# A change to a kernel

A Trainium2 kernel in raw Bass. Each change is traced through the code before it is run; then its result is given, and at the end why.

## The inputs

From the reference program:

~~~python
D_MODEL = 2048
BATCH = 1
SEQ = 256
DEPTH = 1
CHUNK = 64
EPS = 1e-6
MIX_WIDTH = D_MODEL
RET_HEAD_DIM = 128
RET_WIDTH = MIX_WIDTH // 2
RET_HEADS = RET_WIDTH // RET_HEAD_DIM
ROPE_BASE = 10000.0
SWA_HEAD_DIM = 64
SWA_WIDTH = MIX_WIDTH - RET_WIDTH
SWA_HEADS = SWA_WIDTH // SWA_HEAD_DIM
SWA_GQA_RATIO = 8
SWA_KV_HEADS = SWA_HEADS // SWA_GQA_RATIO
SWA_WINDOW = 128
WINDOW_CHUNKS = SWA_WINDOW // CHUNK
RET_COLS = 4 * RET_WIDTH
SWA_Q_COLS = SWA_HEADS * SWA_HEAD_DIM
SWA_KV_COLS = SWA_KV_HEADS * SWA_HEAD_DIM
SWA_COLS = SWA_Q_COLS + 2 * SWA_KV_COLS
IN_COLS = RET_COLS + SWA_COLS
D_FF = ((8 * D_MODEL // 3 + 255) // 256) * 256
CONV_WIDTH = 3
NEG_INF = -1e30
kernel_name = "hybrid_retention_swa_sink_convglu"
_drawn_inputs = setup_inputs
def setup_inputs(seed: int = 0) -> dict:
    key = jax.random.key(seed)
    ks = jax.random.split(key, 13)
    f32 = jnp.float32
    nrm = lambda k, shape: jax.random.normal(k, shape, f32)
    return {
        "x": nrm(ks[0], (BATCH, SEQ, D_MODEL)),
        "ln1": 1.0 + 0.02 * nrm(ks[1], (DEPTH, D_MODEL)),
        "w_in": nrm(ks[2], (DEPTH, D_MODEL, IN_COLS)) * D_MODEL ** -0.5,
        "b_swa": 0.02 * nrm(ks[3], (DEPTH, SWA_COLS)),
        "ret_gn": 1.0 + 0.02 * nrm(ks[4], (DEPTH, RET_WIDTH)),
        "sinks": nrm(ks[5], (DEPTH, SWA_HEADS)),
        "w_out": nrm(ks[6], (DEPTH, MIX_WIDTH, D_MODEL)) * MIX_WIDTH ** -0.5,
        "ln2": 1.0 + 0.02 * nrm(ks[7], (DEPTH, D_MODEL)),
        "w_ffn_in": nrm(ks[8], (DEPTH, D_MODEL, 2 * D_FF)) * D_MODEL ** -0.5,
        "conv_w": nrm(ks[9], (DEPTH, CONV_WIDTH, D_FF)) * CONV_WIDTH ** -0.5,
        "conv_b": 0.02 * nrm(ks[10], (DEPTH, D_FF)),
        "w_ffn_out": nrm(ks[11], (DEPTH, D_FF, D_MODEL)) * D_FF ** -0.5,
        "ln_f": 1.0 + 0.02 * nrm(ks[12], (D_MODEL,)),
    }
def setup_inputs(seed=0):
    import zlib
    import numpy as np
    out = dict(_drawn_inputs(seed))
    spreads = {}
    factors = {'ln1': 2.961,
     'b_swa': 12.85,
     'ret_gn': 6.66,
     'sinks': 64.0,
     'ln2': 10.507,
     'conv_b': 14.99,
     'ln_f': 8.467}
    for name, (base, spread) in spreads.items():
        noise = np.random.default_rng([zlib.crc32(name.encode()), seed]).standard_normal(out[name].shape)
        drawn = base * np.exp(spread * noise) if base else spread * noise
        out[name] = __import__('jax').numpy.asarray(drawn.astype(out[name].dtype))
    for name, factor in factors.items():
        out[name] = (out[name] * factor).astype(out[name].dtype)
    return out
~~~

## The kernel

This version passes the check below. Parts that the changes do not touch are left out, as marked.

~~~python
from contextlib import ExitStack
import numpy as np
import concourse.bass as bass
from concourse import mybir
F32 = mybir.dt.float32
F32R = mybir.dt.float32r
BF16 = mybir.dt.bfloat16
I32 = mybir.dt.int32
ALU = mybir.AluOpType
ACT = mybir.ActivationFunctionType
AX_X = mybir.AxisListType.X
P = 128
D_MODEL = 2048
SEQ = 256
TOK = SEQ // P
KT = D_MODEL // P
COLS = 512
EPS = 1e-6
# ... lines 19 to 31 left out
GROUPS = D_FF // COLS
FT = COLS // P
BLOCKS = D_MODEL // COLS
# ... lines 35 to 46 left out
FFN_TILE = OUT_TILE + 8 * BLOCKS
GROUP_TILES = 16
DOWN_TILE = FFN_TILE + GROUP_TILES * GROUPS
FFT = D_FF // P
TILES = DOWN_TILE + 2 * FFT
PAIR_RING = 3
DOWN_PAIRS = FFT // 2
LAST_PAIR = 2 * DOWN_PAIRS - 1
S_PAIRS = list(range(3, 18, 2))
# ... lines 56 to 62 stand in the diff
C_GN = C_LN2 + KT
C_QB = C_GN + RET_HEADS
C_CB = C_QB + PAIRS
C_W01 = C_CB + D_FF // P
C_W2 = C_W01 + 2 * (D_FF // P)
N_COLS = C_W2 + D_FF // P
COL_SETS = [(C_LN1, C_LN2), (C_LN2, C_W01), (C_W01, C_W2), (C_W2, N_COLS)]
# ... lines 70 to 76 stand in the diff
TURN_AFTER = {17: 0, 19: 1, 26: 2}
def is_seven(pair):
    return pair % DOWN_PAIRS in S_SLOT
def sevens_before(pair):
    return sum(is_seven(p) for p in range(pair))
def is_head_tile(n):
    return HEAD_TILE <= n < OUT_TILE
def landed_value(n):
    return 16 * sum(2 if is_head_tile(m) else 1 for m in range(n % RAW, n + 1, RAW))
def build(nc, x, ln1, w_in, b_swa, ret_gn, sinks, w_out, ln2, w_ffn_in, conv_w, conv_b, w_ffn_out,
          ln_f, ident_in, rope_in, mask_in, decay_in, y):
    x_v = x.rearrange("b (t p) d -> (b p) t d", p=P)
    y_v = y.rearrange("b (t p) d -> (b p) t d", p=P)
# ... lines 90 to 92 left out
    w_ffn_in_v = w_ffn_in.rearrange("l (t p) n -> (l p) t n", p=P)
    w_ffn_out_v = w_ffn_out.rearrange("l (t p) n -> (l p) t n", p=P)
    b_swa_row = b_swa.rearrange("l n -> (l n)")
    with ExitStack() as ctx:
        def sb(name, shape, dt=F32, scope=ctx):
            return scope.enter_context(nc.sbuf_tensor(name, shape, dt))
        def sem(name):
            return ctx.enter_context(nc.semaphore(name))
# ... lines 101 to 111 stand in the diff
        w_lo = sb("w_lo", [P, SPLIT, 2 * COLS], F32R)
        part1 = ctx.enter_context(ExitStack())
        def s1(name, shape, dt=F32):
            return sb(name, shape, dt, part1)
        h_both = s1("h_both", [P, KT, 2, SEQ], F32R)
        h_hi, h_lo = h_both[:, :, 0, :], h_both[:, :, 1, :]
        mix_hi = s1("mix_hi", [P, KT, SEQ], F32R)
        mix_lo = s1("mix_lo", [P, KT, SEQ], F32R)
# ... lines 120 to 159 left out
        w_hi_third = sb("w_hi_third", [P, 2, 2 * COLS], F32R)
# ... lines 161 to 163 left out
        last_squares = sb("last_squares", [P, 2, SEQ])
        under_h = sb("under_h", [P, COLS])
        over_g = ctx.enter_context(ExitStack())
        y_tok = sb("y_tok", [P, TOK, D_MODEL], scope=over_g)
        lnf_row = sb("lnf_row", [P, D_MODEL], scope=over_g)
# ... lines 169 to 174 left out
        u_sum = sb("u_sum", [P, COLS], scope=over_sums)
# ... lines 176 to 182 left out
        def pair_hi(r):
            return (w_hi[:, 0:2, :], w_hi[:, 2:4, :], w_hi_third[:])[r % PAIR_RING]
        def pair_lo(r):
            return (w_lo[:, 0:2, :], w_lo[:, 2:4, :], w_lo_third[:])[r % PAIR_RING]
# ... lines 187 to 189 left out
        def part_hi(r):
            return (g_hi[:, 0], g_hi[:, 1], g_hi_third[:])[r % PAIR_RING]
        def part_lo(r):
            return (g_lo[:, 0], g_lo[:, 1], g_lo_third[:])[r % PAIR_RING]
# ... lines 194 to 198 left out
        acc0, acc1, bank_s, bank_tr = (ctx.enter_context(nc.psum_tensor(name, [P, 2, COLS], F32))
# ... lines 200 to 203 left out
        a_banks, b_banks = (acc0, bank_s), (acc1, bank_tr)
# ... lines 205 to 207 left out
        tile_used = sem("tile_used")
# ... lines 209 to 212 left out
        x_landed = [sem(f"x_landed{c}") for c in range(BLOCKS)]
# ... lines 214 to 229 left out
        sumsq_ready = sem("sumsq_ready")
# ... lines 231 to 284 left out
        sq_sum_ready = sem("sq_sum_ready")
        rest_ready = sem("rest_ready")
# ... lines 287 to 295 left out
        g_ready = sem("g_ready")
        g_hi_ready = sem("g_hi_ready")
        g_lo_ready = sem("g_lo_ready")
        g_sums_ready = sem("g_sums_ready")
        t_sum_ready = sem("t_sum_ready")
        t_hi_ready = sem("t_hi_ready")
        t_lo_ready = sem("t_lo_ready")
        u_ready = sem("u_ready")
# ... lines 304 to 309 stand in the diff
        y_stored = sem("y_stored")
        block = ctx.enter_context(nc.Block())
        @block.sync
        def _(sp):
            def free_raw(n):
                if not isinstance(n, int) or n >= RAW:
                    sp.wait_ge(lo_ready, n - RAW + 1)
            def load(n, slot, source):
# ... lines 318 to 328 left out
            def load_q(n):
                b, k = divmod(n - Q_TILE, 8)
# ... lines 331 to 339 left out
            def load_down_static(m):
                n = DOWN_TILE + m - RAW
                if n >= DOWN_TILE and is_seven((n - DOWN_TILE) // 2):
                    sp.wait_ge(t_sum_ready, 4 * sevens_before((n - DOWN_TILE) // 2 + 1))
                load_down(DOWN_TILE + m, (DOWN_TILE + m) % RAW, m % FFT, m // FFT)
            def load_half(half, x_sem, kv_sem):
                own, w = slice(half * SEQ, (half + 1) * SEQ), slice(half * COLS, (half + 1) * COLS)
                sp.dma_start(x_res[:, :, own], x_v[:, :, own]).then_inc(x_sem, 16)
# ... lines 348 to 351 left out
            for c in range(1, BLOCKS):
                own = slice(c * COLS, (c + 1) * COLS)
                sp.dma_start(x_res[:, :, own], x_v[:, :, own]).then_inc(x_landed[c], 16)
# ... lines 355 to 377 left out
                    load_up(f * GROUP_TILES + (n + k), (n + k) % RAW, k, f * COLS + COLS)
                for k in range(8):
                    load_up(f * GROUP_TILES + (n + 8 + k), (n + 8 + k) % RAW, k, f * COLS + (COLS + D_FF))
            for m in range(16):
                load_down_static(m)
            for m in range(16, 2 * FFT):
                load_down_static(m)
                if m == 2 * (DOWN_PAIRS + 14) + 1:
# ... lines 386 to 392 stand in the diff
        @block.tensor
        def _(pe):
            mm, turn = nc.tensor.matmul, nc.tensor.transpose
            def three_pass(out, lhs_hi, lhs_lo, rhs_hi, rhs_lo, first, last):
                mm(out, lhs_hi, rhs_hi, start=first, stop=False, skip_group_check=True)
                mm(out, lhs_hi, rhs_lo, start=False, stop=False, skip_group_check=True)
                return mm(out, lhs_lo, rhs_hi, start=False, stop=last, skip_group_check=True)
            def half_tile(t, slot, banks, act_hi, act_lo, row_blocks, first, last):
                width = 2 * COLS // len(row_blocks)
                for q, kt in enumerate(row_blocks):
                    own, w = slice(t * P, (t + 1) * P), slice(q * width, (q + 1) * width)
                    ins = three_pass(banks[t][:, 0:width], act_hi[:, kt, own], act_lo[:, kt, own],
# ... lines 405 to 407 left out
            def tile(n, slot, banks, act_hi, act_lo, row_blocks, first, last):
                pe.wait_ge(lo_ready, n + 1)
                half_tile(0, slot, banks, act_hi, act_lo, row_blocks, first, last)
                half_tile(1, slot, banks, act_hi, act_lo, row_blocks, first, last).then_inc(tile_used, 1)
            def x_turn(g, before):
                if g >= 4:
                    pe.wait_ge(h_lo_ready, before + g - 3)
                for q in range(2):
                    for t in range(TOK):
                        c = (2 * g + q) * P
                        ins = turn(turn_banks[g % 4][:, (2 * q + t) * P:(2 * q + t + 1) * P],
                                   x_res[:, t, c:c + P], ident[:])
                ins.then_inc(h_turned, 1)
            def cols_turn(i, bank):
                c0, c1 = COL_SETS[i]
                return turn(bank[:, c0:c1], rows[0:c1 - c0, i, :], ident[0:c1 - c0, 0:c1 - c0])
# ... lines 424 to 426 left out
            def kv_half(m, half):
# ... lines 428 to 432 left out
                for t in range(TOK):
                    own = slice(t * P, (t + 1) * P)
                    for q in (2 * half, 2 * half + 1):
                        kt, w = 4 * m + q, slice(q * KV_COLS, (q + 1) * KV_COLS)
                        ins = three_pass(acc[1][t][:, 0:KV_COLS], h_hi[:, kt, own], h_lo[:, kt, own],
                                         w_hi[:, m, w], w_lo[:, m, w], kt == 0, kt == KT - 1)
                if half == 1:
                    ins.then_inc(tile_used, 1)
# ... lines 441 to 467 left out
            def up_tile(n, slot, banks, k):
# ... lines 469 to 488 left out
                ins.then_inc(tile_used, 1)
# ... lines 490 to 616 left out
            def down_part(r, half, t, c, banks, first, last):
                own, block = slice(c * COLS, (c + 1) * COLS), 2 * half + t
                return three_pass(banks[c][:, t, :], part_hi(r)[:, block, :], part_lo(r)[:, block, :],
                                  pair_hi(r)[:, half, own], pair_lo(r)[:, half, own], first, last)
            def eight_products(r, banks, first=False, last=False):
                pe.wait_ge(g_lo_ready, r + 1)
                for half in range(2):
                    pe.wait_ge(lo_ready, DOWN_TILE + 2 * r + (half + 1 if r < 2 else 2))
                    for t in range(TOK):
                        for c in range(2):
                            ins = down_part(r, half, t, c, banks, first and half == 0, last and half == 1)
                    ins.then_inc(tile_used, 1)
            def seven_products(r, banks, others, first, last):
                hi_g, lo_g, hi_b, lo_b = part_hi(r), part_lo(r), pair_hi(r), pair_lo(r)
                left, right = slice(0, COLS), slice(COLS, 2 * COLS)
                def product(out, block, rhs_hi, rhs_lo, starts, stops):
                    return three_pass(out, hi_g[:, block, :], lo_g[:, block, :], rhs_hi, rhs_lo, starts, stops)
                pe.wait_ge(g_lo_ready, r + 1)
                pe.wait_ge(lo_ready, DOWN_TILE + 2 * r + 2)
                product(others[0][:, 0, :], 0, hi_b[:, 0, left], lo_b[:, 0, left], first, last)
                product(banks[0][:, 0, :], 2, hi_b[:, 1, left], lo_b[:, 1, left], False, False)
                product(banks[1][:, 0, :], 6, hi_b[:, 1, right], lo_b[:, 1, right], False, False)
                product(others[0][:, 1, :], 1, hi_b[:, 0, right], lo_b[:, 0, right], first, last)
                pe.wait_ge(t_lo_ready, sevens_before(r) + 1)
                product(others[1][:, 1, :], 5, t_hi[:, 0, :], t_lo[:, 0, :], first, last)
                product(others[1][:, 0, :], 4, t_hi[:, 1, :], t_lo[:, 1, :], first, last)
                product(banks[0][:, 1, :], 3, t_hi[:, 2, :], t_lo[:, 2, :], False, False).then_inc(tile_used, 2)
            def down_pair(r, banks, others):
                p = r % DOWN_PAIRS
                if is_seven(r):
                    seven_products(r, banks, others, p == S_PAIRS[0], p == S_PAIRS[-1])
                else:
                    eight_products(r, banks, p == 0, p == DOWN_PAIRS - 1)
            for k in range(8):
                pe.wait_ge(h_lo_ready, KT // 2 + max(k + 1, 6))
                up_tile(FFN_TILE + k, (FFN_TILE + k) % SPLIT, a_banks, k)
# ... lines 653 to 661 left out
            for k in range(8):
                up_tile(FFN_TILE + 8 + k, (FFN_TILE + 8 + k) % SPLIT, b_banks, k)
            with pe.Fori(0, GROUPS - 1) as f:
                n = FFN_TILE + GROUP_TILES
                up_group(f + 1, f * GROUP_TILES + n, n % SPLIT)
            pe.wait_ge(a_sum_ready, GROUPS * 2)
            for r in range(DOWN_PAIRS):
                if r == S_PAIRS[0]:
# ... lines 670 to 689 stand in the diff
            run = nc.scalar.activation
            def hi(n, turn=0, tiles=0, landings=0):
                if n >= TILES:
                    return
                act.wait_ge(raw_landed[n % RAW], turn * landings + landed_value(n))
                if n >= SPLIT:
                    act.wait_ge(tile_used, turn * tiles + (n - SPLIT + 1))
                run(w_hi[:, n % SPLIT, :], raw[:, n % RAW, :], ACT.Copy).then_inc(hi_ready, 1)
            def hi_half(m, half):
# ... lines 699 to 702 left out
                own = slice(half * COLS, (half + 1) * COLS)
                run(w_hi[:, m, own], raw[:, m, own], ACT.Copy).then_inc((half_hi_ready, hi_ready)[half], 1)
            def turned_hi(g, column, count):
                act.wait_ge(h_turned, count)
                for q in range(2):
                    kt = 2 * g + q
                    ins = run(h_hi[:, kt, :], turn_banks[g % 4][:, q * SEQ:(q + 1) * SEQ], ACT.Copy,
                              scale=cols[:, column + kt:column + kt + 1])
                ins.then_inc(h_hi_ready, 1)
            def to_sbuf(parity, last_tile, ready):
                act.wait_ge(tile_used, last_tile + 1)
                for t in range(TOK):
                    run(proj[:, parity, t, :, :], acc[parity][t][:].rearrange("p (g n) -> p g n", g=4),
                        ACT.Copy, scale=rstd[:, t:t + 1]).then_inc(ready, 1)
# ... lines 717 to 719 left out
            run(gate_t[:, 0, 0:1], ret_p[:, 0:1], ACT.Copy)
# ... lines 721 to 727 left out
            for t in range(TOK):
                hi(SPLIT + 1 + t)
                if t:
                    act.wait_ge(sumsq_ready, t)
                run(x_squares, x_res[:, t, :], ACT.Square, accum_out=sumsq[:, t, 0:1]).then_inc(sumsq_ready, 1)
            for n in range(SPLIT + 1 + TOK, Q_TILE + 12):
                hi(n)
            def q_copy(b):
                act.wait_ge(tile_used, Q_TILE + 8 * (b + 1))
# ... lines 737 to 749 left out
            def tanh_gate(s, j):
                act.wait_ge(head_in_sbuf, s * TOK + TOK)
                run(gate_t[:], proj[:, j, :, 3, :], ACT.Tanh, scale=0.5).then_inc(gate_t_ready, 1)
            def exp_scores(s):
                act.wait_ge(sink_in_ready, s + 1)
                for c in range(4):
                    b, a = divmod(c, 2)
                    keys = slice(b * WINDOW, (b + 1) * WINDOW)
                    run(probs[:, a, keys], probs[:, a, keys], ACT.Exp, bias=neg_max[:, c:c + 1],
                        accum_out=p_sum[:, c:c + 1]).then_inc(probs_ready, 1)
                run(sink_e[:], sink_in[:], ACT.Exp).then_inc(probs_ready, 1)
# ... lines 761 to 767 left out
            def qk_out(s):
                act.wait_ge(qk_turned, s + 1)
                run(qk_t[:], bank_t[:].rearrange("p (w n) -> p w n", w=2), ACT.Copy).then_inc(qk_t_ready, 1)
            def probs_out(s):
                act.wait_ge(probs_turned, s + 1)
                run(p_t[:], bank_s0[:].rearrange("p (a b n) -> p a b n", a=2, b=2), ACT.Copy).then_inc(p_t_ready, 1)
# ... lines 774 to 804 left out
            def square_sum(b, t, added, count, before):
                act.wait_ge(added, count)
                act.wait_ge(sumsq_ready, before)
                run(squares, x_res[:, t, b * COLS:(b + 1) * COLS].rearrange("p (a n) -> p a n", a=2),
                    ACT.Square, accum_out=sumsq[:, t, b:b + 1]).then_inc(sumsq_ready, 1)
            def last_square_sum(c, t, i):
                act.wait_ge(ffn_added, i + 1)
                act.wait_ge(sumsq_ready, TOK + TOK * BLOCKS + i)
                run(last_squares[:], x_res[:, t, c * COLS:(c + 1) * COLS].rearrange("p (a n) -> p a n", a=2),
                    ACT.Square, accum_out=sumsq[:, t, c:c + 1]).then_inc(sumsq_ready, 1)
# ... lines 815 to 825 left out
            def half_copy(banks, group, half, ready):
# ... lines 827 to 829 left out
                run(sums[:, own, :], banks[half][:, :, SEQ:2 * SEQ], ACT.Copy).then_inc(ready, 1)
# ... lines 831 to 842 left out
            def g_round(r):
                if r >= PAIR_RING:
                    act.wait_ge(tile_used, DOWN_TILE + 2 * (r - PAIR_RING + 1))
# ... lines 846 to 851 left out
            def hi_pair(r):
                for n in (DOWN_TILE + 2 * r, DOWN_TILE + 2 * r + 1):
                    act.wait_ge(raw_landed[n % RAW], landed_value(n))
                act.wait_ge(tile_used, DOWN_TILE + 2 * max(0, r - PAIR_RING + 1))
# ... lines 856 to 858 left out
                run(pair_hi(r), pair_raw(r), ACT.Copy).then_inc(hi_ready, 2)
                if is_seven(r):
                    if k:
                        before = max(p for p in range(r) if is_seven(p))
                        act.wait_ge(tile_used, DOWN_TILE + 2 * (before + 1))
                    act.wait_ge(t_sum_ready, 4 * k + 4)
                    run(t_hi[:], t_sum[:], ACT.Copy).then_inc(t_hi_ready, 1)
            def b_copies(group, tiles_before):
                act.wait_ge(tile_used, tiles_before)
                for half in range(2):
                    half_copy(b_banks, group, half, b_copied)
            def up_group(group, n, turn, last=False):
                for k in range(GROUP_TILES):
                    if k == 0:
                        b_copies(group - 1, turn * GROUP_TILES + n)
                    if k == 8:
                        act.wait_ge(tile_used, turn * GROUP_TILES + (n + 8))
                        for half in range(2):
                            half_copy(a_banks, group, half, a_copied)
# ... lines 878 to 888 left out
            act.wait_ge(tile_used, FFN_TILE + 8)
            for half in range(2):
                half_copy(a_banks, 0, half, a_copied)
# ... lines 892 to 900 left out
            b_copies(GROUPS - 1, DOWN_TILE)
            for r in range(2, LAST_PAIR + 1):
                g_round(r)
                hi_pair(r)
                if r in X_OUT_AT:
                    sweep = r // DOWN_PAIRS
                    others = (b_banks, a_banks)[sweep]
                    act.wait_ge(tile_used, DOWN_TILE + 2 * (sweep * DOWN_PAIRS + S_PAIRS[-1] + 1))
                    run(u_sum[:], others[0][:, 0, :], ACT.Copy).then_inc(u_ready, 1)
                if r == DOWN_PAIRS + 2:
                    for t in range(2 * TOK):
# ... lines 912 to 929 stand in the diff
            def lo(n, turn=0, tiles=0):
                if n >= TILES:
                    return
                dve.wait_ge(hi_ready, turn * tiles + (n + 1))
                tt(w_lo[:, n % SPLIT, :], raw[:, n % RAW, :], w_hi[:, n % SPLIT, :].bitcast(F32),
                   ALU.subtract).then_inc(lo_ready, 1)
            def lo_half(m, half):
                dve.wait_ge((half_hi_ready, hi_ready)[half], m + 1)
                own = slice(half * COLS, (half + 1) * COLS)
                tt(w_lo[:, m, own], raw[:, m, own], w_hi[:, m, own].bitcast(F32),
                   ALU.subtract).then_inc((half_lo_ready, lo_ready)[half], 1)
            def turned_lo(g, column, count):
                dve.wait_ge(h_hi_ready, count)
                for q in range(2):
                    kt = 2 * g + q
                    ins = stt(out=h_lo[:, kt, :], in0=turn_banks[g % 4][:, q * SEQ:(q + 1) * SEQ],
                              scalar=cols[:, column + kt:column + kt + 1], in1=h_hi[:, kt, :].bitcast(F32),
                              op0=ALU.mult, op1=ALU.subtract)
                ins.then_inc(h_lo_ready, 1)
            def inverse_root(call, value, out, last_done, own=slice(0, TOK)):
                steps = 0
                guess, less_half, product = root_y[:, own], root_h[:, own], root_t[:, own]
# ... lines 952 to 955 left out
                    dve.wait_ge(root_step, call * ROOT_STEPS + steps)
                ts(less_half, value, -0.5, None, ALU.mult)
                then_wait(ts(guess.bitcast(I32), value.bitcast(I32), -0.5, ROOT_MAGIC, ALU.mult, ALU.add))
                for newton in range(3):
                    then_wait(tt(product, guess, guess, ALU.mult))
                    then_wait(tt(product, product, less_half, ALU.mult))
                    if newton < 2:
# ... lines 963 to 978 stand in the diff
                ts(less_half, meansq[:, own], -0.5, None, ALU.mult)
                ts(guess.bitcast(I32), meansq[:, own].bitcast(I32), -0.5, ROOT_MAGIC, ALU.mult, ALU.add
                   ).then_inc(root_step, 1)
                for newton in range(3):
                    dve.wait_ge(root_step, steps + 2 * newton + 1)
                    stt(out=product, in0=guess, scalar=less_half, in1=guess, op0=ALU.mult, op1=ALU.mult
                        ).then_inc(root_step, 1)
                    dve.wait_ge(root_step, steps + 2 * newton + 2)
                    if newton < 2:
                        stt(out=guess, in0=product, scalar=1.5, in1=guess, op0=ALU.add, op1=ALU.mult
                            ).then_inc(root_step, 1)
                stt(out=rstd[:, own], in0=product, scalar=1.5, in1=guess, op0=ALU.add, op1=ALU.mult
                    ).then_inc(rstd_ready, 1)
            def inverse_rms(squares_counted, which, own=slice(0, TOK)):
                dve.wait_ge(sumsq_ready, squares_counted)
                if which == 1:
                    sums = sumsq[:, :, 0]
                else:
                    nc.vector.reduce_sum(sq_sum[:, own], sumsq[:, own, :], AX_X).then_inc(sq_sum_ready, 1)
                    dve.wait_ge(sq_sum_ready, which - 1)
                    sums = sq_sum[:, own]
                ts(meansq[:, own], sums, 1.0 / D_MODEL, EPS, ALU.mult, ALU.add).then_inc(meansq_ready, 1)
                dve.wait_ge(meansq_ready, which)
                inverse_root(0 if which == 1 else RET_HEADS + which - 1, meansq[:, own], rstd[:, own], rstd_ready, own)
            def cols_out(bank, c0, c1, which):
                dve.wait_ge(cols_turned, which)
                nc.vector.tensor_copy(cols[:, c0:c1], bank[:, c0:c1]).then_inc(cols_ready, 1)
# ... lines 1006 to 1015 left out
            ts(cols[:, C_GN:C_GN + RET_HEADS], cols[:, C_GN:C_GN + RET_HEADS], 0.5, None,
               ALU.mult).then_inc(gain_ready, 1)
# ... lines 1018 to 1021 left out
            dve.wait_ge(tile_used, Q_TILE)
            dve.wait_ge(bias_landed, 16)
            dve.wait_ge(rstd_ready, 1)
            for t in range(TOK):
                stt(out=kv_tok[:, t, :], in0=acc[1][t][:, 0:KV_COLS], scalar=rstd[:, t:t + 1], in1=kv_bias[:],
                    op0=ALU.mult, op1=ALU.add).then_inc(kv_ready, 1)
# ... lines 1028 to 1043 left out
            def q_out(b):
                for half in range(2):
# ... lines 1046 to 1048 left out
                    tt(own, (a_banks, b_banks)[b][half][:, :, 0:SEQ], own, ALU.add).then_inc(q_summed, 1)
                    dve.wait_ge(q_summed, done)
                    tt(own, own, q_rstd_row[:].unsqueeze(1).broadcast_to([P, 2, SEQ]), ALU.mult).then_inc(q_scaled, 1)
                    dve.wait_ge(q_scaled, done)
                    for pair in (first, first + 1):
                        ts(q_t[:, pair, :], q_t[:, pair, :], cols[:, C_QB + pair:C_QB + pair + 1], SWA_DIM ** -0.5,
                           ALU.add, ALU.mult).then_inc(q_ready, 1)
# ... lines 1056 to 1063 left out
            ts(neg_sink[:], neg_sink[:], -1.0, None, ALU.mult).then_inc(neg_sink_ready, 1)
# ... lines 1065 to 1071 left out
            def mask_scores(s):
                dve.wait_ge(scores_done, s + 1)
                for a, bank in enumerate((bank_s0, bank_s1)):
                    tt(probs[:, a, :], bank[:, 0:TOK * WINDOW], mask[:], ALU.add).then_inc(masked, 1)
            def score_max(s, pair):
                dve.wait_ge(masked, s * 2 + 2)
                for b, keys in enumerate((slice(0, WINDOW), slice(WINDOW, 2 * WINDOW))):
                    nc.vector.reduce_max(row_max[:, 2 * b:2 * b + 2], probs[:, :, keys], AX_X).then_inc(row_max_ready, 1)
                sinks2 = neg_sink[:, bass.ds(pair * 2, 2)].unsqueeze(1).broadcast_to([P, TOK, 2])
                dve.wait_ge(row_max_ready, s * 2 + 2)
                stt(out=neg_max[:].rearrange("p (b a) -> p b a", b=TOK),
                    in0=row_max[:].rearrange("p (b a) -> p b a", b=TOK), scalar=-1.0, in1=sinks2,
                    op0=ALU.mult, op1=ALU.min).then_inc(neg_max_ready, 1)
# ... lines 1085 to 1087 left out
            def rotate(s, j):
                dve.wait_ge(head_in_sbuf, s * TOK + TOK)
                tt(rot_a[:], proj[:, j, :, 0:2, :],
                   rope[:, :, 0:1, :].broadcast_to([P, TOK, 2, P]), ALU.mult).then_inc(rot_a_ready, 1)
                dve.wait_ge(rot_a_ready, s + 1)
                dve.wait_ge(rot_b_ready, s * 4 + 4)
                tt(qk_rot[:], rot_a[:], rot_b[:], ALU.add).then_inc(rot_ready, 1)
            def swish(s, j):
                dve.wait_ge(gate_t_ready, s + 1)
                stt(out=gate[:], in0=gate_t[:], scalar=1.0, in1=proj[:, j, :, 3, :],
                    op0=ALU.add, op1=ALU.mult).then_inc(gate_ready, 1)
            def denominators(s):
                dve.wait_ge(probs_ready, s * 5 + 5)
                tt(denom[:], p_sum[:], sink_e[:], ALU.add).then_inc(denom_ready, 1)
                dve.wait_ge(denom_ready, s + 1)
                nc.vector.reciprocal(r_denom[:], denom[:]).then_inc(r_denom_ready, 1)
            def decay_scores(s):
                dve.wait_ge(ret_scores_done, s + 1)
                tt(ret_p[:, 0:2 * P].unsqueeze(1), bank_r[:, 0:2 * P].unsqueeze(1), decay[:, bass.ds(s, 1), :],
                   ALU.mult).then_inc(ret_p_ready, 1)
                tt(ret_p[:, 2 * P:3 * P].unsqueeze(1), bank_r[:, 2 * P:3 * P].unsqueeze(1),
                   decay[:, bass.ds(s, 1), 0:P], ALU.mult).then_inc(ret_p_ready, 1)
            def group_norm(s, split):
# ... lines 1111 to 1118 left out
                ts(o_var[:], o_mv[:, :, 1], EPS, None, ALU.add).then_inc(o_var_ready, 1)
# ... lines 1120 to 1122 left out
                for t in range(TOK):
                    ts(o_norm[:, t, :], bank_t[:, t * P:(t + 1) * P], o_mv[:, t, 0:1], o_rstd[:, t:t + 1],
                       ALU.subtract, ALU.mult).then_inc(o_norm_ready, 1)
            def mix_out(s, pair):
                dve.wait_ge(mix_hi_ready, s * 2 + 2)
                own, other = bass.ds(s, 1), bass.ds(pair + RET_HEADS, 1)
                stt(out=mix_lo[:, own, :], in0=bank_r[:, 0:SEQ].unsqueeze(1), scalar=cols[:, bass.ds(s + C_GN, 1)],
                    in1=mix_hi[:, own, :].bitcast(F32), op0=ALU.mult, op1=ALU.subtract).then_inc(mix_lo_ready, 1)
# ... lines 1131 to 1154 left out
            def add_block(b, last_tile, banks, added):
                dve.wait_ge(tile_used, last_tile + 1)
                for t in range(TOK):
                    own = x_res[:, t, b * COLS:(b + 1) * COLS]
                    tt(own, own, banks[t][:], ALU.add).then_inc(added, 1)
# ... lines 1160 to 1169 left out
            def sum_a(group, half):
                own = slice(2 * half, 2 * half + 2)
                dve.wait_ge(a_copied, group * 2 + (half + 1))
                tt(sums[:, own, :], a_banks[half][:, :, 0:SEQ], sums[:, own, :], ALU.add).then_inc(a_sum_ready, 1)
                dve.wait_ge(a_sum_ready, group * 2 + (half + 1))
                tt(sums[:, own, :], sums[:, own, :], rstd_row[:].unsqueeze(1).broadcast_to([P, 2, SEQ]),
                   ALU.mult).then_inc(a_norm_ready, 1)
# ... lines 1177 to 1189 left out
            def gate_b(group, half):
                own = slice(2 * half, 2 * half + 2)
                dve.wait_ge(b_copied, group * 2 + (half + 1))
                tt(sums[:, own, :], b_banks[half][:, :, 0:SEQ], sums[:, own, :], ALU.add).then_inc(b_sum_ready, 1)
                dve.wait_ge(b_sum_ready, group * 2 + (half + 1))
                dve.wait_ge(gate_ready2, group * 2 + (half + 1))
                tt(g_tok[:, bass.ds(group * FT + 2 * half, 2), :], sums[:, own, :], conv[:, own, :],
                   ALU.mult).then_inc(g_ready, 1)
# ... lines 1198 to 1204 left out
            def token_sums(k):
# ... lines 1206 to 1217 left out
                tt(out, in0, in1, op).then_inc(g_sums_ready, 1)
# ... lines 1219 to 1255 left out
            def weight_sums(r):
# ... lines 1257 to 1260 left out
                for n in (DOWN_TILE + 2 * r, DOWN_TILE + 2 * r + 1):
# ... lines 1262 to 1264 left out
                tt(t_sum[:, 0, :], b22, b12, ALU.subtract).then_inc(t_sum_ready, 1)
                tt(b12, b12, b11, ALU.subtract).then_inc(t_sum_ready, 1)
                dve.wait_ge(t_sum_ready, 4 * k + 2)
                tt(t_sum[:, 1, :], b22, b12, ALU.subtract).then_inc(t_sum_ready, 1)
                dve.wait_ge(t_sum_ready, 4 * k + 3)
                tt(t_sum[:, 2, :], b21, t_sum[:, 1, :], ALU.subtract).then_inc(t_sum_ready, 1)
            def lo_pair(r):
                dve.wait_ge(hi_ready, DOWN_TILE + 2 * r + 2)
                tt(pair_lo(r), pair_raw(r), pair_hi(r).bitcast(F32), ALU.subtract).then_inc(lo_ready, 2)
                if is_seven(r):
                    dve.wait_ge(t_hi_ready, sevens_before(r) + 1)
                    tt(t_lo[:], t_sum[:], t_hi[:].bitcast(F32), ALU.subtract).then_inc(t_lo_ready, 1)
            def others_out(sweep):
                others = (b_banks, a_banks)[sweep]
                x_0, x_1, x_2, x_3 = others[0][:, 0, :], others[0][:, 1, :], others[1][:, 0, :], others[1][:, 1, :]
                c0, c1 = (slice((2 * sweep + c) * COLS, (2 * sweep + c + 1) * COLS) for c in range(2))
                y11, y21, y_2 = x_res[:, 0, c0], x_res[:, 1, c0], x_res[:, :, c1]
                y2_ = x_res[:, 1, 2 * sweep * COLS:2 * (sweep + 1) * COLS].rearrange("p (c n) -> p c n", c=2)
                done = sweep * X_ADDS
                def wide(ap):
                    return ap.unsqueeze(1).broadcast_to([P, 2, COLS])
                dve.wait_ge(tile_used, DOWN_TILE + 2 * (sweep * DOWN_PAIRS + S_PAIRS[-1] + 1))
                dve.wait_ge(u_ready, sweep + 1)
                tt(u_sum[:], u_sum[:], x_2, ALU.add).then_inc(x_added, 1)
                tt(y11, y11, x_0, ALU.add).then_inc(x_added, 1)
                dve.wait_ge(x_added, done + 1)
                tt(y_2, y_2, wide(u_sum[:]), ALU.add).then_inc(x_added, 1)
                tt(y21, y21, u_sum[:], ALU.add).then_inc(x_added, 1)
                dve.wait_ge(x_added, done + 3)
# ... lines 1294 to 1299 stand in the diff
            def times_gain(c, t, count):
                own = slice(c * COLS, (c + 1) * COLS)
                dve.wait_ge(ffn_added, count)
                tt(y_tok[:, t, own], x_res[:, t, own], lnf_row[:, own], ALU.mult).then_inc(scaled, 1)
            for r in range(2, LAST_PAIR + 1):
                g_rest(r)
# ... lines 1306 to 1313 stand in the diff
                    for i in range(2 * TOK):
                        add_out(i // TOK, i % TOK, a_banks)
                if r == DOWN_PAIRS + GAIN_AT:
# ... lines 1317 to 1334 stand in the diff
                nc.gpsimd.tensor_copy(q_now[:, j, :].unsqueeze(1), q_t[:, bass.ds(pair, 1), :]).then_inc(q_now_ready, 1)
            def attention_step(s, j, next_pair):
                pool.wait_ge(head_in_sbuf, s * TOK + TOK)
                for t in range(TOK):
                    for half in range(2):
                        own, other = slice(64 * half, 64 * half + 64), slice(64 - 64 * half, 128 - 64 * half)
                        nc.gpsimd.tensor_tensor(rot_b[:, t, :, own], proj[:, j, t, 0:2, other],
                                                rope[:, t, 1:2, own].broadcast_to([P, 2, 64]),
                                                ALU.mult).then_inc(rot_b_ready, 1)
# ... lines 1344 to 1348 left out
                nc.gpsimd.tensor_tensor(mix_tok[:], gate[:], o_norm[:], ALU.mult).then_inc(ret_ready, 1)
            for source, at, count in ((ln2, C_LN2, KT), (ret_gn, C_GN, RET_HEADS), (conv_b, C_CB, D_FF // P)):
                pool.dma_start(rows[at - C_LN2:at - C_LN2 + count, 1, :],
# ... lines 1352 to 1357 left out
            pool.wait_ge(x_landed[BLOCKS - 1], 16)
# ... lines 1359 to 1372 left out
            def scale_gate(group):
                for half in range(2):
                    own = slice(2 * half, 2 * half + 2)
                    pool.wait_ge(gelu_ready, group * 2 + (half + 1))
                    nc.gpsimd.tensor_tensor(conv[:, own, :], conv[:, own, :],
                                            rstd_row[:].unsqueeze(1).broadcast_to([P, 2, SEQ]),
                                            ALU.mult).then_inc(gate_ready2, 1)
# ... lines 1380 to 1383 left out
    half = RET_DIM // 2
# ... lines 1385 to 1397 left out
    return (np.eye(P, dtype=np.float32), rope.astype(np.float32), mask.astype(np.float32),
            np.ascontiguousarray(decay.transpose(1, 0, 2)).astype(np.float32))
# ... lines 1400 to 1414 left out
~~~

## The check

Each version is built for the chip and then run in the instruction-level simulator with its race detector on. The run must end, and the outputs must be finite and agree with the reference within bounds. A version can fail by a data race, a semaphore race, a deadlock, NaN or inf, wrong values, a read of memory that it has not written, or a refusal by the build. The simulator fills memory that was never written with NaN and refuses most reads of bytes that still belong to an earlier tile.

## Change 1, to the kernel above

~~~diff
--- before.py
+++ after.py
@@ -56,7 +56,8 @@
 S_SLOT = {pair: i for i, pair in enumerate(S_PAIRS)}
 S_SUMS = 4
 X_ADDS = 6
-X_OUT_AT = (20, 43)
+X_LAST = 8
+X_OUT_AT = (20, 42)
 GAIN_AT = 18
 C_LN1 = 0
 C_LN2 = C_LN1 + KT
@@ -70,7 +71,7 @@
 OUT_ROWS = [(0, 1), (2, 3), (4, 5), (8, 9), (10, 12), (13, 14), (6, 11), (7, 15)]
 OUT_NEEDS = [6, 6, 6, 6, 6, 6, 7, 8]
 Y_PARTS0 = [slice(0, 1024), slice(1024, 2048)]
-Y_PARTS1 = [slice(0, 512), slice(512, 1280), slice(1280, 2048)]
+Y_PARTS1 = [slice(0, 512), slice(512, 1536), slice(1536, 2048)]
 LAST_BANKS = [(2, 0), (3, 0), (2, 1), (3, 1)]
 OUT_ORDER = ([(0, t) for t in range(7)] + [(1, t) for t in range(7)] + [(0, 7), (1, 7)]
              + [(b, t) for b in (2, 3) for t in range(8)])
@@ -101,11 +102,12 @@
         ident = sb("ident", [P, P])
         cols = sb("cols", [P, N_COLS])
         sumsq = sb("sumsq", [P, TOK, BLOCKS])
+        last_sumsq = sb("last_sumsq", [P, 2])
         sq_sum = sb("sq_sum", [P, TOK])
         meansq = sb("meansq", [P, TOK])
         rstd = sb("rstd", [P, TOK])
         root_y, root_h, root_t = (sb(f"root_{c}", [P, TOK]) for c in "yht")
-        to_2048 = sb("to_2048", [P, 72])
+        to_2048 = sb("to_2048", [P, 64])
         x_res = sb("x_res", [P, TOK, D_MODEL])
         raw = sb("raw", [P, RAW, 2 * COLS])
         w_hi = sb("w_hi", [P, SPLIT, 2 * COLS], F32R)
@@ -304,6 +306,8 @@
         x_added = sem("x_added")
         ffn_added = sem("ffn_added")
         last_done = sem("last_done")
+        half_added = sem("half_added")
+        half_squared = sem("half_squared")
         scaled = sem("scaled")
         y_by_act = sem("y_by_act")
         y_by_dve = sem("y_by_dve")
@@ -386,7 +390,7 @@
                     sp.wait_ge(g_lo_ready, DOWN_PAIRS + 12)
                     sp.dma_start(lnf_row[:], ln_f.partition_broadcast(P)).then_inc(lnf_landed, 16)
             for t, part, ready, count in ((0, Y_PARTS0[0], y_by_act, 1), (0, Y_PARTS0[1], y_by_act, 2),
-                                          (1, Y_PARTS1[0], y_by_dve, 1), (1, Y_PARTS1[1], y_by_dve, 2)):
+                                          (1, Y_PARTS1[0], y_by_dve, 1), (1, Y_PARTS1[2], y_by_dve, 2)):
                 sp.wait_ge(ready, count)
                 sp.dma_start(y_v[:, t, part], y_tok[:, t, part]).then_inc(y_stored, 16)
             sp.wait_ge(y_stored, 5 * 16)
@@ -670,20 +674,29 @@
                     pe.wait_ge(b_sum_ready, GROUPS * 2)
                 down_pair(r, a_banks, b_banks)
             pe.wait_ge(x_added, X_ADDS)
-            for r in range(DOWN_PAIRS, LAST_PAIR - 1):
+            for r in range(DOWN_PAIRS, LAST_PAIR - 2):
                 if r == DOWN_PAIRS + S_PAIRS[0]:
                     pe.wait_ge(ffn_added, 2 * TOK)
                 down_pair(r, b_banks, a_banks)
-            for c, m in ((0, 84), (0, 85), (0, 86), (1, 84), (1, 85), (1, 86), (0, 87), (1, 87)):
+            for c, m in ((0, 82), (0, 83), (0, 84), (0, 85), (1, 82), (1, 83), (1, 84), (1, 85),
+                         (0, 86), (0, 87), (1, 86), (1, 87)):
                 if c == 0:
                     pe.wait_ge(lo_ready, DOWN_TILE + 2 * (m // 2) + 2)
                     pe.wait_ge(g_lo_ready, m // 2 + 1)
                 ins = down_part(m // 2, m % 2, 0, c, b_banks, False, m == 87)
                 if m == 87:
                     ins.then_inc(last_done, 1)
-            for c in range(2):
-                for m in range(84, 88):
-                    ins = down_part(m // 2, m % 2, 1, c, b_banks, False, m == 87)
+            for m in range(82, 88):
+                ins = down_part(m // 2, m % 2, 1, 0, b_banks, False, m == 87)
+            ins.then_inc(last_done, 1)
+            pe.wait_ge(x_added, X_ADDS + 2)
+            for q, out in ((0, b_banks[1][:, 1, 0:SEQ]), (1, a_banks[0][:, 0, 0:SEQ])):
+                for m in range(82, 88):
+                    r, half = divmod(m, 2)
+                    own = slice(COLS + q * SEQ, COLS + (q + 1) * SEQ)
+                    ins = three_pass(out, part_hi(r)[:, 2 * half + 1, :],
+                                     part_lo(r)[:, 2 * half + 1, :], pair_hi(r)[:, half, own],
+                                     pair_lo(r)[:, half, own], q == 1 and m == 82, m == 87)
                 ins.then_inc(last_done, 1)
         @block.scalar
         def _(act):
@@ -912,18 +925,23 @@
                         last_square_sum(t // TOK, t % TOK, t)
             def scale_out(t, part):
                 run(y_tok[:, t, part], y_tok[:, t, part], ACT.Copy, scale=rstd[:, t:t + 1]).then_inc(y_by_act, 1)
-            for i, (c, t) in enumerate(LAST_BANKS):
+            for i, (c, t) in enumerate(LAST_BANKS[0:3]):
                 last_square_sum(c, t, 2 * TOK + i)
                 if (c, t) == (BLOCKS - 1, 0):
                     act.wait_ge(rstd_ready, 3)
                     act.wait_ge(scaled, TOK * 2 + 2)
                     scale_out(0, Y_PARTS0[0])
-            scale_out(0, Y_PARTS0[1])
+                    scale_out(0, Y_PARTS0[1])
+            for q in range(2):
+                act.wait_ge(half_added, q + 1)
+                act.wait_ge(sumsq_ready, TOK + TOK * BLOCKS + 2 * TOK + 3)
+                run(last_squares[:, q, :], x_res[:, 1, 3 * COLS + q * SEQ:3 * COLS + (q + 1) * SEQ],
+                    ACT.Square, accum_out=last_sumsq[:, q:q + 1]).then_inc(half_squared, 1)
             act.wait_ge(rstd_ready, 4)
-            act.wait_ge(scaled, TOK * BLOCKS)
-            scale_out(1, Y_PARTS1[2])
+            act.wait_ge(scaled, TOK * BLOCKS - 1)
+            scale_out(1, Y_PARTS1[1])
             act.wait_ge(y_by_act, 3)
-            act.dma_start(y_v[:, 1, Y_PARTS1[2]], y_tok[:, 1, Y_PARTS1[2]]).then_inc(y_stored, 16)
+            act.dma_start(y_v[:, 1, Y_PARTS1[1]], y_tok[:, 1, Y_PARTS1[1]]).then_inc(y_stored, 16)
         @block.vector
         def _(dve):
             tt, ts, stt = nc.vector.tensor_tensor, nc.vector.tensor_scalar, nc.vector.scalar_tensor_tensor
@@ -963,16 +981,17 @@
                         then_wait(stt(out=guess, in0=product, scalar=1.5, in1=guess, op0=ALU.add, op1=ALU.mult))
                 assert steps == ROOT_STEPS
                 stt(out=out, in0=product, scalar=1.5, in1=guess, op0=ALU.add, op1=ALU.mult).then_inc(last_done, 1)
-            def last_inverse_rms(t, before, count, which):
+            def other_squares(t, before, which):
                 own = slice(t, t + 1)
-                guess, less_half, product = root_y[:, own], root_h[:, own], root_t[:, own]
                 dve.wait_ge(sumsq_ready, before)
                 nc.vector.reduce_sum(sq_sum[:, own], sumsq[:, own, 0:BLOCKS - 1], AX_X).then_inc(sq_sum_ready, 1)
                 dve.wait_ge(sq_sum_ready, which - 1)
                 ts(sq_sum[:, own], sq_sum[:, own], 1.0 / D_MODEL, EPS, ALU.mult, ALU.add).then_inc(rest_ready, 1)
+            def last_inverse_rms(t, last_sum, which):
+                own = slice(t, t + 1)
+                guess, less_half, product = root_y[:, own], root_h[:, own], root_t[:, own]
                 dve.wait_ge(rest_ready, t + 1)
-                dve.wait_ge(sumsq_ready, count)
-                ts(meansq[:, own], sumsq[:, t, BLOCKS - 1:BLOCKS], 1.0 / D_MODEL, sq_sum[:, own], ALU.mult, ALU.add
+                ts(meansq[:, own], last_sum, 1.0 / D_MODEL, sq_sum[:, own], ALU.mult, ALU.add
                    ).then_inc(meansq_ready, 1)
                 dve.wait_ge(meansq_ready, which)
                 steps = (RET_HEADS + 2) * ROOT_STEPS + t * LAST_STEPS
@@ -1294,6 +1313,28 @@
                 tt(y_2, y_2, wide(x_1), ALU.add).then_inc(x_added, 1)
                 dve.wait_ge(x_added, done + 5)
                 tt(y2_, y2_, wide(x_3), ALU.add).then_inc(x_added, 1)
+            def last_others_out(part):
+                x_0, x_1, x_2, x_3 = a_banks[0][:, 0, :], a_banks[0][:, 1, :], a_banks[1][:, 0, :], a_banks[1][:, 1, :]
+                c0, c1 = (slice((2 + c) * COLS, (3 + c) * COLS) for c in range(2))
+                y11, y12, y21, y22 = x_res[:, 0, c0], x_res[:, 0, c1], x_res[:, 1, c0], x_res[:, 1, c1]
+                y2_ = x_res[:, 1, 2 * COLS:4 * COLS].rearrange("p (c n) -> p c n", c=2)
+                if part == 0:
+                    dve.wait_ge(tile_used, DOWN_TILE + 2 * (DOWN_PAIRS + S_PAIRS[-1] + 1))
+                    dve.wait_ge(u_ready, 2)
+                    tt(u_sum[:], u_sum[:], x_2, ALU.add).then_inc(x_added, 1)
+                    tt(y11, y11, x_0, ALU.add).then_inc(x_added, 1)
+                    dve.wait_ge(x_added, X_ADDS + 1)
+                    tt(y12, y12, u_sum[:], ALU.add).then_inc(x_added, 1)
+                if part == 1:
+                    dve.wait_ge(x_added, X_ADDS + 3)
+                    tt(y12, y12, x_1, ALU.add).then_inc(x_added, 1)
+                    tt(y22, y22, u_sum[:], ALU.add).then_inc(x_added, 1)
+                    tt(y21, y21, u_sum[:], ALU.add).then_inc(x_added, 1)
+                if part == 2:
+                    dve.wait_ge(x_added, X_ADDS + 5)
+                    tt(y22, y22, x_1, ALU.add).then_inc(x_added, 1)
+                    dve.wait_ge(x_added, X_ADDS + 7)
+                    tt(y2_, y2_, x_3.unsqueeze(1).broadcast_to([P, 2, COLS]), ALU.add).then_inc(x_added, 1)
             def add_out(c, t, banks):
                 own = x_res[:, t, c * COLS:(c + 1) * COLS]
                 tt(own, own, banks[c % 2][:, t, :], ALU.add).then_inc(ffn_added, 1)
@@ -1306,8 +1347,10 @@
                 if r < LAST_PAIR and is_seven(r + 1):
                     weight_sums(r + 1)
                 lo_pair(r)
-                if r in X_OUT_AT:
-                    others_out(r // DOWN_PAIRS)
+                if r == X_OUT_AT[0]:
+                    others_out(0)
+                if r == X_OUT_AT[1]:
+                    last_others_out(0)
                 if r == DOWN_PAIRS + 1:
                     dve.wait_ge(tile_used, DOWN_TILE + FFT)
                     dve.wait_ge(x_added, X_ADDS)
@@ -1317,18 +1360,40 @@
                     dve.wait_ge(lnf_landed, 16)
                     for i in range(2 * TOK):
                         times_gain(i // TOK, i % TOK, i + 1)
-            dve.wait_ge(x_added, 2 * X_ADDS)
-            for i, (c, t) in enumerate(LAST_BANKS):
+            last_others_out(1)
+            dve.wait_ge(x_added, X_ADDS + X_LAST - 2)
+            counted = TOK + TOK * BLOCKS + TOK * 2
+            for i, (c, t) in enumerate(LAST_BANKS[0:3]):
+                if c == BLOCKS - 1:
+                    other_squares(t, counted + i, 3 + t)
                 dve.wait_ge(last_done, i + 1)
                 add_out(c, t, b_banks)
                 times_gain(c, t, 2 * TOK + i + 1)
-                if (c, t) == (BLOCKS - 1, 0):
-                    last_inverse_rms(0, TOK + TOK * BLOCKS + TOK * 2 + i, TOK + TOK * BLOCKS + TOK * 2 + i + 1, 3)
-            last_inverse_rms(1, TOK + TOK * BLOCKS + TOK * BLOCKS - 1, TOK + TOK * BLOCKS + TOK * BLOCKS, 4)
+                if c == BLOCKS - 1:
+                    dve.wait_ge(sumsq_ready, counted + i + 1)
+                    last_inverse_rms(t, sumsq[:, t, BLOCKS - 1:BLOCKS], 3 + t)
+                    last_others_out(2)
+                    dve.wait_ge(x_added, X_ADDS + X_LAST)
+            dve.wait_ge(last_done, 4)
+            own, second = x_res[:, 1, 3 * COLS:4 * COLS], x_res[:, 1, 3 * COLS + SEQ:4 * COLS]
+            tt(own, own, b_banks[1][:, 1, :], ALU.add).then_inc(half_added, 1)
+            dve.wait_ge(half_added, 1)
+            dve.wait_ge(last_done, 5)
+            tt(second, second, a_banks[0][:, 0, 0:SEQ], ALU.add).then_inc(half_added, 1)
+            dve.wait_ge(sumsq_ready, counted + 3)
+            nc.vector.reduce_sum(sq_sum[:, 1:2], sumsq[:, 1, 0:BLOCKS - 1], AX_X).then_inc(sq_sum_ready, 1)
+            dve.wait_ge(sq_sum_ready, 3)
+            dve.wait_ge(half_squared, 1)
+            tt(sq_sum[:, 1:2], sq_sum[:, 1:2], last_sumsq[:, 0:1], ALU.add).then_inc(sq_sum_ready, 1)
+            dve.wait_ge(sq_sum_ready, 4)
+            ts(sq_sum[:, 1:2], sq_sum[:, 1:2], 1.0 / D_MODEL, EPS, ALU.mult, ALU.add).then_inc(rest_ready, 1)
+            dve.wait_ge(half_squared, 2)
+            last_inverse_rms(1, last_sumsq[:, 1:2], 4)
             dve.wait_ge(rstd_ready, 4)
-            dve.wait_ge(scaled, TOK * BLOCKS)
-            for part in Y_PARTS1[0:2]:
-                ts(y_tok[:, 1, part], y_tok[:, 1, part], rstd[:, 1:2], None, ALU.mult).then_inc(y_by_dve, 1)
+            dve.wait_ge(scaled, TOK * BLOCKS - 1)
+            ts(y_tok[:, 1, Y_PARTS1[0]], y_tok[:, 1, Y_PARTS1[0]], rstd[:, 1:2], None, ALU.mult).then_inc(y_by_dve, 1)
+            stt(out=y_tok[:, 1, Y_PARTS1[2]], in0=x_res[:, 1, Y_PARTS1[2]], scalar=rstd[:, 1:2],
+                in1=lnf_row[:, Y_PARTS1[2]], op0=ALU.mult, op1=ALU.mult).then_inc(y_by_dve, 1)
         @block.gpsimd
         def _(pool):
             def query_copy(j, pair):
~~~

### Trace

1. The hunks, in order.
- Constants: `X_LAST = 8` added; `X_OUT_AT` becomes (20, 42).
- `Y_PARTS1` becomes 0:512, 512:1536, 1536:2048.
- SBUF: `last_sumsq` [P, 2] added; `to_2048` goes from 72 to 64 columns.
- Semaphores `half_added`, `half_squared` added.
- SP: the second token-1 store uses `Y_PARTS1[2]`.
- PE: `down_pair` stops one pair earlier; the tail covers m = 82..87; token 1, block 3 is split into `b_banks[1][:, 1, 0:SEQ]` and `a_banks[0][:, 0, 0:SEQ]`; `last_done` gets five increments.
- ACT: three `last_square_sum` calls, two half squares into `last_squares` and `last_sumsq`, `scale_out` moved.
- DVE: `other_squares` split out of `last_inverse_rms`.
- DVE: `last_others_out(part)` added (`x_res`, `u_sum`, `a_banks`, `x_added`).
- DVE: its part 0 is called at r = 42.
- DVE: new tail on `sq_sum`, `sq_sum_ready`, `rest_ready`, `y_tok`.

2. Numbers. D_FF = 5632, FFT = 44, DOWN_PAIRS = 22, LAST_PAIR = 43, SEQ = 256, BLOCKS = 4, `counted` = 2 + 8 + 4 = 14. The seven-product pairs of sweep 1 are the odd ones of 25..39. By tensor size, SBUF grows by 8 bytes and shrinks by 32.

3. PE tail and the ring. `range(22, 41)` ends at r = 40; the tail uses pairs 41, 42, 43, ring slots 2, 0, 1, all distinct. `g_round(43)` and `hi_pair(43)` wait for `tile_used` at DOWN_TILE + 2·41 = +82, reached after pair 40 (two increments per pair, 41 pairs). The printed waits need no increment from the tail. For c = 0, m = 82 PE waits `lo_ready` +84 and `g_lo_ready` 42; for m = 86, +88 and 44. All later products read pairs already waited for.

4. Accumulation. q = 0 continues columns 0:256 of `b_banks[1][:, 1, :]` with start False. q = 1 starts a fresh group in `a_banks[0][:, 0, 0:SEQ]` at m = 82. Columns 256:512 of `b_banks[1][:, 1]` hold pairs 22..40. DVE adds the whole bank to `own`, then the fresh bank to `second`, so every row block is counted once. Each `[:, t, :]` is 512 fp32, one full bank, so the start flag clears only that bank.

5. Is `a_banks[0][:, 0]` (x_0) free when PE restarts it? PE waits `x_added >= X_ADDS + 2 = 8`. In part 0 increment 7 is the `u_sum` add, increment 8 is `tt(y11, y11, x_0)`, the last DVE read of x_0. The ACT copy into `u_sum` is covered by `dve.wait_ge(u_ready, 2)` before both. Later DVE reads use x_1 (`a_banks[0][:, 1]`) and x_3, which are other banks. The wait closes it.

6. Bank conflict on `b_banks[1][:, 1]`: DVE reads it after `last_done >= 4`, the end of q = 0, while PE has moved to `a_banks[0][:, 0]`. That bank is read after `last_done >= 5`. `add_out(3, 0)` reads `b_banks[1][:, 0]` after `last_done` 2, its final matmul.

7. `x_added` sequence. Part 0: 7 u_sum, 8 y11, 9 y12 += u (after wait 7). Part 1: wait 9; 10 y12 += x_1, 11 y22 += u, 12 y21 += u. `wait_ge(x_added, 12)` precedes the loop. Part 2: wait 11; 13 y22 += x_1; wait 13; 14 y2_ += x_3; then wait 14. The printed part of `others_out` gives y11 x_0, y12 u and x_1, y21 u and x_3, y22 u, x_1 and x_3, with one line between left out. That function has X_ADDS = 6 increments: four printed before the gap, and two in the diff context, so the count is complete. The new sums match term for term.

8. ACT at r = 42: `u_sum` copy waits `tile_used` +2·(22 + 17 + 1) = +80, reachable. It precedes `g_round(43)`, with no cycle against DVE's part 0.

9. DVE loop against ACT squares. i = 0, (2,0): `add_out` gives `ffn_added` 5, ACT squares to `sumsq_ready` 15, `scaled` 5. i = 1, (3,0): `other_squares(0, 15, 3)` reduces blocks 0..2; `sq_sum_ready` was 1 after `inverse_rms` which = 2, becomes 2, wait 2. `add_out` gives 6, square gives 16, wait 16, `last_inverse_rms(0)` gives `rstd_ready` 3. i = 2, (2,1): after wait 14 on `x_added`, `ffn_added` 7, `scaled` 7. ACT runs both `scale_out(0, ...)` after `rstd_ready` 3 and `scaled` 6, then squares (2,1) to 17. ACT's waits depend only on earlier DVE work, so no cycle forms.

10. Half squares. q = 0 waits `half_added` 1 and `sumsq_ready` 17, which orders its write of `last_squares[:, 0]` after the full-tile write. It reads columns 1536:1792; DVE's `second` write touches 1792:2048, disjoint. q = 1 waits `half_added` 2 and writes `last_squares[:, 1]` and `last_sumsq[:, 1]`, disjoint from q = 0. Both columns of `last_sumsq` are written before DVE reads them under `half_squared` 1 and 2.

11. `sq_sum[:, 1]`. The reduce waits `sumsq_ready` 17 and raises `sq_sum_ready` to 3; wait 3; the add raises 4; wait 4; the scale raises `rest_ready` to 2; `last_inverse_rms(1, ...)` waits `rest_ready` 2 and `meansq_ready` 4. The sum is blocks 0..2, plus both halves, over D_MODEL, plus EPS once. Each read-after-write on DVE has a wait, as the Trainium skill's "VectorE: DVE Perf Modes" requires, since the drain does not make it safe. The earlier reader of `sq_sum[:, 1]` is the which = 2 `ts`, covered by `meansq_ready` waits.

12. Output. `scaled` ends at 7 = TOK·BLOCKS − 1, covering token 1 blocks 0..2, columns 0:1536. DVE scales 0:512, ACT 512:1536, disjoint. The `stt` writes 1536:2048 from `x_res`, `rstd` and `lnf_row`. Is its read of `second` ordered after the write? DVE waited `half_squared` 2, which follows ACT's wait on `half_added` 2. `lnf_landed` was waited at GAIN_AT. All three inputs are SBUF from partition 0. Stores: `y_by_act` 1, 2 (SP), 3 (ACT), `y_by_dve` 1, 2 in the order parts 0, 2; five stores give 80.

13. First write of `y_tok[:, 1, 1536:2048]` is now this `stt`, later than the `times_gain` it replaces. `root_y`, `root_h`, `root_t` are per-token columns, untouched. No printed line reads or writes `to_2048`.

14. Semaphore races. `last_done` has one incrementing engine; matmuls complete in program order per the Trainium skill's "TensorE: Matmul & The Clock Gate". `half_added`, `x_added` and `sq_sum_ready` come from DVE alone, `half_squared` from ACT alone. Removed with pair 41's `eight_products`: its `g_lo_ready` and `lo_ready` waits, replaced in step 3, and `tile_used` +84, which left-out lines in `g_rest` may wait on; by the ring formula pair 43 needs +82.

15. Weighing. No printed line shows a race, cycle, unwritten read or wrong sum. The riskiest new access is the start matmul into `a_banks[0][:, 0, 0:SEQ]`, closed by `pe.wait_ge(x_added, X_ADDS + 2)`. The version is expected to pass.

Verdict before the run: it passes the check (chance of passing: 82 in 100).

### Result

The version passed the check.

## Why change 1 passed

A near version failed with a data race:

~~~text
PsumBankConflict: PSUM bank conflict (core 0): DVE READ(bank_tr) and the earlier PE WRITE(bank_tr) both use PSUM bank 7, partitions 0-31, and nothing orders them: the earlier instruction is PE instruction #5667 and engine DVE is only synchronized with PE instructions through #5649.
Prior Instruction I-4120 :  PE Matmult out=[dt.float32@bank_tr_set+768:[[1024, 128], [1, 256]]] in=[dt.float32r@w_hi_set+3840:[[4096, 128], [1, 256]], dt.float32r@g_lo_set+1408:[[2048, 128], [1, 128]]] start_tensor_calc=False stop_tensor_calc=True tile_size=(128, 128) tile_position=(0, 0)  update:S[last_done]++1
[cut]
~~~

From that version to this one:

~~~diff
--- before.py
+++ after.py
@@ -690,11 +690,12 @@
                 ins = down_part(m // 2, m % 2, 1, 0, b_banks, False, m == 87)
             ins.then_inc(last_done, 1)
-            for q in range(2):
+            pe.wait_ge(x_added, X_ADDS + 2)
+            for q, out in ((0, b_banks[1][:, 1, 0:SEQ]), (1, a_banks[0][:, 0, 0:SEQ])):
                 for m in range(82, 88):
                     r, half = divmod(m, 2)
                     own = slice(COLS + q * SEQ, COLS + (q + 1) * SEQ)
-                    ins = three_pass(b_banks[1][:, 1, q * SEQ:(q + 1) * SEQ], part_hi(r)[:, 2 * half + 1, :],
+                    ins = three_pass(out, part_hi(r)[:, 2 * half + 1, :],
                                      part_lo(r)[:, 2 * half + 1, :], pair_hi(r)[:, half, own],
-                                     pair_lo(r)[:, half, own], False, m == 87)
+                                     pair_lo(r)[:, half, own], q == 1 and m == 82, m == 87)
                 ins.then_inc(last_done, 1)
         @block.scalar
@@ -1374,8 +1375,10 @@
                     last_others_out(2)
                     dve.wait_ge(x_added, X_ADDS + X_LAST)
-            for q in range(2):
-                own = x_res[:, 1, 3 * COLS + q * SEQ:3 * COLS + (q + 1) * SEQ]
-                dve.wait_ge(last_done, 4 + q)
-                tt(own, own, b_banks[1][:, 1, q * SEQ:(q + 1) * SEQ], ALU.add).then_inc(half_added, 1)
+            dve.wait_ge(last_done, 4)
+            own, second = x_res[:, 1, 3 * COLS:4 * COLS], x_res[:, 1, 3 * COLS + SEQ:4 * COLS]
+            tt(own, own, b_banks[1][:, 1, :], ALU.add).then_inc(half_added, 1)
+            dve.wait_ge(half_added, 1)
+            dve.wait_ge(last_done, 5)
+            tt(second, second, a_banks[0][:, 0, 0:SEQ], ALU.add).then_inc(half_added, 1)
             dve.wait_ge(sumsq_ready, counted + 3)
             nc.vector.reduce_sum(sq_sum[:, 1:2], sumsq[:, 1, 0:BLOCKS - 1], AX_X).then_inc(sq_sum_ready, 1)
~~~

The tightest place is the split of token 1, block 3. The rule comes from the Trainium skill's "PSUM — Partial Sum Buffer": two engines on one bank and quadrant collide even at disjoint columns. The message agrees.

The near version wrote both halves into `b_banks[1][:, 1, q * SEQ:(q + 1) * SEQ]`, one bank of `bank_tr`. The prior instruction I-4120 writes `bank_tr_set+768` (512 + 256), stops its group and raises `last_done`: the last matmul for q = 1. DVE is synchronized through #5649, 18 before #5667, which matches the 6 × 3 matmuls of q = 1. The message is cut before the DVE read, but that count fixes it as the q = 0 add after `dve.wait_ge(last_done, 4 + q)`, the only DVE read of that bank between `last_done` 4 and 5.

This version sends q = 1 to `a_banks[0][:, 0, 0:SEQ]`, so `dve.wait_ge(last_done, 4)` follows the last write to that bank of `bank_tr`. DVE adds the whole bank, then adds `second` after `half_added` 1 and `last_done` 5. The start flag `q == 1 and m == 82` discards the old x_0 contents, and `pe.wait_ge(x_added, X_ADDS + 2)` holds PE until increment 8, the last read of x_0; no run of this layout without that wait is shown. The simulator pass settles nothing about the chip.

The trace in hindsight. Step 6 decided it, with steps 4 and 5: DVE reads `b_banks[1][:, 1]` after `last_done` 4, when PE has moved to another bank.

Step 4, "hold pairs 22..40", is false: `seven_products` does not write `banks[1][:, 1]`, so it holds 11 of those 19 pairs; the other 8 arrive through `last_others_out`.

Step 7, "one line between left out", is false: no line of `others_out` is left out.

Steps 9 and 11 rested on the left-out which = 2 call of `inverse_rms`, step 14 on `g_rest`. The pass settles these for the check: nothing stalls on the removed `tile_used` +84.

To carry over. When a final matmul group is split by columns so that DVE can read the first part early, and nothing orders that read against the second part's matmuls, check that the second part goes to a different PSUM bank, since disjoint columns of one bank and quadrant still collide. Check also that the borrowed bank gets a start flag and a wait on its last reader.
